# A change to a kernel

A Trainium2 kernel in raw Bass. Each change is traced through the code before it is run; then its result is given, and at the end why.

## The inputs

From the reference program:

~~~python
D_MODEL = 1024
BATCH = 1
SEQ = 256
DEPTH = 4
GRID_W = 64
CTX_LEN = 256
N_MIXERS = 3
EPS = 1e-6
NEG_INF = -1e30
ROPE_BASE = 10000.0
ADA_STD = 0.02
A_HEADS = 16
A_KV_HEADS = 4
A_HEAD_DIM = 64
A_WINDOW = 128
A_BLOCK = 128
A_WIDTH = A_HEADS * A_HEAD_DIM
A_KV_WIDTH = A_KV_HEADS * A_HEAD_DIM
A_IN = 2 * A_WIDTH + 2 * A_KV_WIDTH
B_HEADS = 8
B_NOPE = 128
B_ROPE = 64
B_VDIM = 128
B_Q_RANK = 256
B_KV_RANK = 128
B_BLOCK = 128
B_WIDTH = B_HEADS * B_VDIM
B_IN = B_Q_RANK + B_KV_RANK + B_ROPE + B_WIDTH
C_HEADS = 4
C_QK_DIM = 128
C_V_DIM = 256
C_QK_WIDTH = C_HEADS * C_QK_DIM
C_WIDTH = C_HEADS * C_V_DIM
C_CONV = 5
C_CHUNK = 128
C_IN = 2 * C_QK_WIDTH + 3 * C_WIDTH + 4 * C_HEADS
F_BIAS = 3.0
DEPTH_2 = 1
HEAD_DIM = 64
NSA_HEADS = 8
NSA_KV_GROUPS = 2
SWA_HEADS = 8
SWA_KV_GROUPS = 2
FOX_HEADS = 8
MIX_WIDTH = 8 * HEAD_DIM
N_BRANCH = 3
Q_BLOCK = 128
CMP_LEN = 32
CMP_STRIDE = 16
CMP_HIDDEN = 256
SLC_LEN = 64
SLC_TOPK = 8
NSA_WINDOW = 256
SWA_WINDOW = 128
def setup_inputs(seed=0):
    out = dict(first_inputs(seed))
    for name, value in second_inputs(seed + 1).items():
        if name != "x":
            out[name + "_2"] = value
    return out
def setup_inputs(seed=0):
    import zlib
    import numpy as np
    out = dict(_drawn_inputs(seed))
    spreads = {}
    factors = {'l0_sink': 8.0,
     'l1_g_qa': 3.462,
     'l3_sink': 8.0,
     'norm_mix_2': 3.319,
     'qk_gain_2': 5.247,
     'cmp_pos_2': 4.487,
     'sinks_2': 22.164,
     'conv_b_2': 6.197,
     'norm_ffn_2': 4.503}
    for name, (base, spread) in spreads.items():
        noise = np.random.default_rng([zlib.crc32(name.encode()), seed]).standard_normal(out[name].shape)
        drawn = base * np.exp(spread * noise) if base else spread * noise
        out[name] = jnp.asarray(drawn.astype(out[name].dtype))
    for name, factor in factors.items():
        out[name] = (out[name] * factor).astype(out[name].dtype)
    return out
~~~

## The kernel

This version passes the check below. Parts that the changes do not touch are left out, as marked.

~~~python
from contextlib import ExitStack
import numpy as np
import concourse.bass as bass
from concourse import mybir
F32 = mybir.dt.float32
R32 = mybir.dt.float32r
BF16 = mybir.dt.bfloat16
ACT = mybir.ActivationFunctionType
ALU = mybir.AluOpType
AX = mybir.AxisListType
NEG = -1.0e30
FLOOR = -3.0e38
# ... lines 13 to 16 left out
CT, LAT = 0, 1
# ... lines 18 to 22 left out
    def wait_ge(self, name, value):
        if self.seen.get(name, 0) < value:
            self.seen[name] = value
            self.e.wait_ge(self.sems[name], value)
# ... lines 27 to 36 left out
    def activation(self, *a, **k):
        return self.e.activation(*a, **k)
# ... lines 39 to 44 left out
    def scalar_tensor_tensor(self, *a, **k):
        return self.e.scalar_tensor_tensor(*a, **k)
# ... lines 47 to 60 left out
class Chunk:
    def __init__(self, job, k0, k1):
        self.job, self.k0, self.k1 = job, k0, k1
        self.raw = self.sem = self.nth = self.before = self.off = None
class Piece:
    def __init__(self, job, k0, k1):
        self.job, self.k0, self.k1 = job, k0, k1
# ... lines 68 to 94 left out
def job(key, name, c0, w, kt=8, r0=0, split=True, lead=()):
    return Job(key, [(0, name, lead, r0, c0, w)], kt, w, split)
def ada(l, part, j):
    return job(("ada", l, part, j), f"l{l}_w_ada", 1024 * part + 256 * j, 256, split=False)
def gate_jobs(l):
    return [ada(l, 2, j) for j in range(4)]
# ... lines 101 to 106 left out
def next_job(l, n):
    return [ada(l + 1, *NEXT[n])] if l < 3 else []
def plan_a(l):
    n = f"l{l}_w_in"
    jobs = [job(("k", l), n, 1024, 256), job(("v", l), n, 1280, 256)] + gate_jobs(l)
    for t in range(8):
        jobs += [job(("q", l, t), n, 128 * t, 128), job(("z", l, t), n, 1536 + 128 * t, 128)] + next_job(l, t)
    return jobs
def plan_b(l):
    n, u = f"l{l}_w_in", f"l{l}_w_uq"
    def z(h):
        return [job(("zb", h), n, 448 + 128 * h, 128)]
    def uq(p):
        c = 384 * p
        parts = [(0, u, (), 0, c + 128, 64), (64, u, (), 0, c + 320, 64), (128, u, (), 0, c, 128), (256, u, (), 0, c + 192, 128)]
# ... lines 122 to 128 stand in the diff
def plan_c(l):
    n = f"l{l}_w_in"
    jobs = []
    for b, (kind, j) in enumerate((("qkv", 0),) + BLOCKS_C):
        if kind == "qkv":
            jobs += [job(("qc", j), n, 128 * j, 128), job(("kc", j), n, 512 + 128 * j, 128), job(("vc", j), n, 1024 + 256 * j, 256)]
        else:
            jobs += [job(("oc", j), n, 2048 + 256 * j, 256), job(("zc", j), n, 3072 + 256 * j, 256)]
        if b == 0:
            jobs += gate_jobs(l) + [job(("gates",), n, 4096, 16)]
        jobs += next_job(l, b)
# ... lines 140 to 150 left out
def plan_2():
    j2 = lambda key, name, c0, w, **kw: job(key, name, c0, w, lead=0, **kw)
# ... lines 153 to 157 left out
    jobs = [p(512), p(768), p(1024), small, p(0), w1(0, 0), p(256), w1(0, 1), w1(1, 0), p(1816), w1(1, 1)]
# ... lines 159 to 171 left out
def plan():
    jobs = [ada(0, part, j) for part, j in NEXT]
    for l, mix in enumerate((plan_a, plan_b, plan_c, plan_a)):
        jobs += mix(l) + [job(("out", l, j), f"l{l}_w_out", 256 * j, 256) for j in range(4)]
# ... lines 176 to 193 left out
def chunks_before(slot):
    return 192 * slot // SLOTS_2
LAST_2 = [next(s for s in range(SLOTS_2) if chunks_before(s + 1) > 16 * x + 15) for x in range(12)]
SLOTS_B = 30
LAG_B = 2
# ... lines 199 to 205 stand in the diff
K_AT = {0: 0, 1: 4, 3: 12}
KL_AT = {0: 0, 1: 4, 3: 6}
V_AT = {0: 0, 1: 2, 2: 10, 3: 18}
Q_AT = {0: 0, 1: 8, 2: 12, 3: 20}
Z_AT = {0: 0, 1: 8, 2: 16, 3: 24}
ZZ_AT = {0: 0, 1: 8, 3: 16}
ROW_BANK = (0, 0, 4, 0)
SEMS = (
# ... lines 214 to 217 left out
    "hi", "lo", "ada", "ada_ev", "ada_col", "ada_dst", "gate_hi", "gate_lo", "gate_row", "gate_g",
# ... lines 219 to 222 left out
    "k_mm", "k_ev", "k_rope", "k_hi", "k_lo", "v_mm", "v_ev", "q_mm", "q_ev", "q_rope", "q_hi", "q_lo",
    "z_mm", "z_th", "z", "gf", "g_hi", "g", "band", "sink",
    "low_mm", "low_sq", "low_n", "low_t", "low_f", "low_hi", "low_lo", "pf",
# ... lines 226 to 231 left out
class Weights:
    def __init__(self, jobs, dram, areas, hi, lo, placed, spent):
        self.jobs = {j.key: j for j in jobs}
# ... lines 235 to 244 left out
        for j in jobs:
            if j.key[0] == "ada" and j.key[2] == 2:
                j.ring = 2
            elif j.key[0] == "ada" and j.key[1] == 0:
                j.ring = 1
            for c in j.chunks:
# ... lines 251 to 254 left out
                elif len(mine) >= n:
# ... lines 256 to 263 left out
            for x, p in enumerate(j.pieces):
# ... lines 265 to 270 left out
                p.before = [spent(held[-HELD].job.key)] if len(held) >= HELD else []
                held.append(p)
    def read_by(self, c, spent):
        if not c.job.split:
            return spent(c.job.key)
        return ("lo", max(p.n for p in c.job.pieces if p.k0 < c.k1) + 1)
    def first(self, key):
# ... lines 278 to 280 left out
class Net:
    def __init__(self, nc, ctx, ins, out):
# ... lines 283 to 285 left out
        self.Hh, self.Hl = sb("Hh", [128, 8, 512], R32), sb("Hl", [128, 8, 512], R32)
# ... lines 287 to 306 left out
        self.ps = [ctx.enter_context(nc.psum_tensor(f"ps{i}", [128, 512], F32)) for i in range(8)]
        self.S = {n: ctx.enter_context(nc.semaphore("s_" + n)) for n in SEMS}
# ... lines 309 to 318 left out
        jobs = plan()
# ... lines 320 to 333 left out
    def spent(self, key):
# ... lines 335 to 337 left out
        if kind in ("k", "v"):
            return ("k_mm", K_AT[key[1]] + 4) if kind == "k" else ("v_mm", V_AT[key[1]] + 2)
# ... lines 340 to 344 left out
        if kind in ("qa", "kva"):
            return ("low_mm", 3 if kind == "qa" else 4)
        if kind == "uq":
            return ("qn_mm", 2 * key[1] + 2)
        if kind == "ukv":
            return ("k_mm", K_AT[1] + 2 * key[1] + 2)
        if kind == "zb":
# ... lines 352 to 354 left out
        if kind in ("vc", "zc"):
            return (kind[0] + "_mm", (V_AT if kind == "vc" else Z_AT)[2] + 2 * key[1] + 2)
        if kind == "oc":
            return ("oc_mm", 2 * key[1] + 2)
        if kind == "gates":
# ... lines 360 to 369 left out
    def h_at(self, l, s, kp):
        return 8 * l + 4 * s + kp + 1
    def chunk_a(self, pe, key, k, c0, m, out, Hh, Hl, cols, kt=8):
        j = self.w.jobs[key]
        pe.wait_ge("lo", j.piece(k).n + 1)
        wh, wl = j.hi(k)[:, c0:c0 + m], j.lo(k)[:, c0:c0 + m]
        pe.matmul(out, wh, Hh[:, k, cols], start=k == 0, stop=False)
        pe.matmul(out, wh, Hl[:, k, cols], start=False, stop=False)
        return pe.matmul(out, wl, Hh[:, k, cols], start=False, stop=k == kt - 1)
    def chunk_b(self, pe, key, k, c0, n, out, Hh, Hl, t0, kt=8):
# ... lines 380 to 382 left out
        hh, hl = Hh[:, k, t0:t0 + 128], Hl[:, k, t0:t0 + 128]
# ... lines 384 to 386 left out
    def pe_cond(self, pe, key, bank, c0):
        j = self.w.jobs[key]
        for k in range(8):
# ... lines 390 to 392 left out
            mk = pe.matmul(self.ps[bank][q:q + 32, c0:c0 + 256], self.CS[:, k, :], j.raw(k), start=k < 4, stop=k >= 4)
        mk.then_inc(self.S["ada"], 1)
    def pe_cond_cols(self, pe, key, bank):
        n = self.w.col_n[key]
        pe.wait_ge("ada_ev", n + 1)
        for h in range(2):
            mk = pe.matmul(self.ps[bank][:, 256 + 2 * h:258 + 2 * h], self.adaS[:, n % 2, 128 * h:128 * h + 128], self.selB[:, :, 0],
                           start=True, stop=True)
        mk.then_inc(self.S["ada_col"], 1)
    def pe_gate_rows(self, pe, g, bank):
        pe.wait_ge("gate_lo", g + 1)
        for q in range(2):
            o = self.ps[bank][:, 256 * q:256 * q + 256]
# ... lines 406 to 408 left out
    def pe_gates(self, pe, l, x):
        if x < 4:
            if x > 1:
                pe.wait_ge("gate_lo", 4 * l + x - 1)
            if x == (1 if l in (0, 3) else 0):
                pe.wait_ge(*self.gate_bank_free(l))
            self.pe_cond(pe, ("ada", l, 2, x), 3 - x % 2, 0)
        if x > 0:
            if x > 2:
                pe.wait_ge("gate_g", 4 * l + x - 2)
            self.pe_gate_rows(pe, 4 * l + x - 1, ROW_BANK[l] + (x - 1) % 2)
# ... lines 420 to 447 left out
        ps, ident = self.ps, self.ident
# ... lines 449 to 466 left out
    def pe_layer_a(self, pe, l):
        S, ps, w = self.S, self.ps, self.w
# ... lines 469 to 471 left out
        for s in (CT, LAT):
            for t in range(2):
                for k in range(8):
                    pe.wait_ge("h", self.h_at(l, s, k // 2))
# ... lines 476 to 493 left out
        for slot in range(nu + lag + 6):
# ... lines 495 to 498 left out
            if slot < nu:
                which, k0, nk = (0 if 2 * j < per else 1), (16 // per) * j % 8, 16 // per
                key, bank = (("q", "z")[which], l, t), (7, 3)[which]
                if k0 == 0:
                    if which == 0:
                        pe.wait_ge("q_ev", Q_AT[l] + t)
                    else:
                        pe.wait_ge("z", ZZ_AT[l] + t)
# ... lines 507 to 520 left out
            if l == 0:
                x = step_at(slot, per, 0)
                if x is not None:
                    pe.wait_ge("v_ev", 2)
# ... lines 525 to 548 left out
    def pe_score_a(self, pe, l, u):
# ... lines 550 to 557 left out
        else:
            pe.wait_ge("gate_g", 4 * l + 4)
# ... lines 560 to 574 left out
    def pe_value_a(self, pe, l, p):
        V, PT = self.tiles_a()[3], self.att_tiles(l)[1]
# ... lines 577 to 585 left out
        pe.wait_ge("v_ev", V_AT[l] + 2)
# ... lines 587 to 634 left out
    def act_cast(self, act, upto):
        w = self.w
        while self.cast["act"] < upto:
            p = w.pieces[self.cast["act"]]
            c, cols = p.job.chunk(p.k0), (p.k1 - p.k0) * p.job.w
            for name, value in p.before:
                act.wait_ge(name, value)
            act.wait_ge(c.sem, 16 * c.nth)
            raw = c.raw[:, (p.k0 - c.k0) * p.job.w:(p.k1 - c.k0) * p.job.w]
            act.activation(p.hi[:, 0:cols], raw, ACT.Copy).then_inc(self.S["hi"], 1)
            self.cast["act"] += 1
    def dve_cast(self, v, upto):
        while self.cast["dve"] < upto:
            p = self.w.pieces[self.cast["dve"]]
            c, cols = p.job.chunk(p.k0), (p.k1 - p.k0) * p.job.w
            raw = c.raw[:, (p.k0 - c.k0) * p.job.w:(p.k1 - c.k0) * p.job.w]
            v.wait_ge("hi", p.n + 1)
            v.tensor_tensor(p.lo[:, 0:cols], raw, p.hi[:, 0:cols], ALU.subtract).then_inc(self.S["lo"], 1)
            self.cast["dve"] += 1
    def act_start(self, act):
        S, ps = self.S, self.ps
        act.dma_start(self.K[:, 0:384], self.ins["konst"][:, 0:384]).then_inc(S["ld_konst"], 16)
        act.wait_ge("cond_t", 1)
        act.activation(self.F(8576, 16), ps[0][:, 0:16], ACT.Tanh, scale=0.5).then_inc(S["cond_th"], 1)
# ... lines 659 to 672 left out
    def act_cond_ev(self, act, key, bank):
# ... lines 674 to 679 left out
        act.activation(self.adaS[:, n % 2, :], self.ps[bank][:, 0:256], ACT.Copy).then_inc(self.S["ada_ev"], 1)
# ... lines 681 to 688 left out
    def act_hf(self, act, l, s, kp):
        act.wait_ge("turned", self.h_at(l, s, kp))
        act.wait_ge("ada_dst", 8 * l + 2 * kp + 2)
        if kp == 3:
            act.wait_ge("h", self.h_at(l, s, 1))
        for h in range(2):
            kt = 2 * kp + h
            mk = act.activation(self.hf_tiles(l, s)[:, 1, h, :], self.ps[4 * s + kp][:, 256 * h:256 * h + 256], ACT.Identity,
                                scale=self.Ac[:, l % 2, kt, s:s + 1], bias=self.SHc[:, l % 2, kt, s:s + 1])
        mk.then_inc(self.S["hfa"], 1)
    def act_hh(self, act, l, s, kp):
        act.wait_ge(("hf", "hfa")[kp % 2], self.hf_at(l, s, kp))
        o = slice(256 * s, 256 * s + 256)
        act.activation(self.Hh[:, 2 * kp:2 * kp + 2, o], self.hf_tiles(l, s)[:, kp % 2], ACT.Copy).then_inc(self.S["hh"], 1)
# ... lines 703 to 717 left out
        S, a, n = self.S, l // 3, K_AT[l] + 2 * s + t
# ... lines 719 to 737 left out
    def act_layer_a(self, act, l):
        S, ps, w, a = self.S, self.ps, self.w, l // 3
# ... lines 740 to 762 left out
        for slot in range(nu + lag + 7):
# ... lines 764 to 767 left out
            if j == 0 and 0 < t <= 8:
# ... lines 769 to 773 left out
                act.activation(self.z_tile(l, t - 1), ps[3][:, 0:256 * len(streams)], ACT.Tanh, scale=0.5).then_inc(S["z_th"], 1)
# ... lines 775 to 802 left out
    def act_exp(self, act, l, u, sink=True):
# ... lines 804 to 808 left out
        act.activation(rows[:, 0:nk + sink], rows[:, 0:nk + sink], ACT.Exp, bias=st[:, 0:1], scale=-1.0, accum_out=st[:, 1:2]).then_inc(self.S["exp"], 1)
    def sink_n(self, l, u):
        return {0: 0, 3: 64, 4: 96 - 48}[l] + u
    def act_prob_ev(self, act, l, u):
        n, nk = UNIT_AT[l] + u, self.att_keys(l, u)
        PT, bank = self.att_tiles(l)[1], self.ps[2]
# ... lines 815 to 819 left out
        act.activation(PT[0:kw, n % ring, 0:nt, :], bank[0:kw, 0:128 * nt].rearrange("p (k q) -> p k q", k=nt), ACT.Copy).then_inc(self.S["prob_ev"], 1)
# ... lines 821 to 841 left out
    def v_mean(self, v, at, n, cnt):
        ss = self.st[:, at:at + n]
        v.tensor_scalar(ss, ss, 1.0 / cnt, EPS, ALU.mult, ALU.add).then_inc(self.S["ms"], 1)
# ... lines 845 to 862 left out
        mk = v.tensor_tensor(dst, pv, col(self.vc[f"l{l}_b_ada"] + 8 * part + 2 * j), ALU.add)
# ... lines 864 to 879 left out
    def v_hf(self, v, l, s, kp):
        v.wait_ge("turned", self.h_at(l, s, kp))
        v.wait_ge("ada_dst", 8 * l + 2 * kp + 2)
        if kp == 2:
            v.wait_ge("h", self.h_at(l, s, 0))
# ... lines 885 to 890 left out
    def v_hl(self, v, l, s, kp):
        if kp % 2 == 0:
            v.wait_ge("hf", self.hf_at(l, s, kp))
        v.wait_ge("hh", self.h_at(l, s, kp))
# ... lines 895 to 903 left out
    def v_gate_lo(self, v, l, x):
        v.wait_ge("gate_hi", 4 * l + x + 1)
        v.tensor_tensor(self.adaR[:, 1, :], self.ps[3 - x % 2][:, 0:256], self.adaR[:, 0, :],
                        ALU.subtract).then_inc(self.S["gate_lo"], 1)
    def v_gate_g(self, v, l, x):
        g = 4 * l + x
        v.wait_ge("gate_row", g + 1)
        v.wait_ge(f"ld_gate{g % 2}", 32 * (g // 2 + 1))
        bc = lambda a: a[:, g % 2, :].rearrange("p (a b) -> p a b", a=1).to_broadcast([128, 2, 256])
        G = self.G[:, :, 256 * x:256 * x + 256]
        v.step(v.tensor_tensor(G, self.ps[ROW_BANK[l] + x % 2][:, :].rearrange("p (a b) -> p a b", a=2), bc(self.bg), ALU.add))
        v.after()
        v.tensor_tensor(G, G, bc(self.gp), ALU.mult).then_inc(self.S["gate_g"], 1)
    def v_start(self, v):
        S, ps = self.S, self.ps
# ... lines 919 to 958 left out
    def v_values_a(self, v, l, s):
        v.wait_ge("v_mm", V_AT[l] + s + 1)
        v.tensor_copy(self.tiles_a()[3][:, 2 * s:2 * s + 2, :], self.ps[4 * s + 2][:, :].rearrange("p (i c) -> p i c", i=2)).then_inc(self.S["v_ev"], 1)
# ... lines 962 to 967 left out
    def v_layer_a(self, v, l):
        S, ps, w, a = self.S, self.ps, self.w, l // 3
# ... lines 970 to 979 left out
        self.v_gate_lo(v, l, 0)
        for t in range(2):
# ... lines 982 to 984 left out
            self.v_gate_lo(v, l, 1 + t)
            self.v_gate_g(v, l, t)
        self.dve_cast(v, w.first(("q", l, 0)) + 2)
        v.wait_ge("k_rope", 2 * a + 1)
        self.v_k(v, l, LAT, 0)
        self.v_gate_lo(v, l, 3)
        self.v_gate_g(v, l, 2)
        v.wait_ge("k_rope", 2 * a + 2)
        self.v_k(v, l, LAT, 1)
        self.dve_cast(v, w.first(("q", l, 0)) + 4)
        self.v_values_a(v, l, LAT)
        self.v_gate_g(v, l, 3)
        per, lag = 4 * len(streams), LAG_A[l]
        nu = 8 * per
        for slot in range(nu + lag + 8):
# ... lines 1000 to 1015 left out
            if j == 0 and 0 < t <= 8:
                v.wait_ge("z_th", Z_AT[l] + t)
                z = self.z_tile(l, t - 1)
                v.scalar_tensor_tensor(z, z, 1.0, ps[3][:, 0:256 * len(streams)], op0=ALU.add, op1=ALU.mult).then_inc(S["z"], 1)
# ... lines 1020 to 1026 left out
            if 0 <= u < nu and u % 4 == 3:
# ... lines 1028 to 1030 left out
                v.wait_ge("z", ZZ_AT[l] + t0 + 1)
                v.scalar_tensor_tensor(self.F(13312, 2, 256)[:, m % 2, :], ps[5 - u // 4 % 2][:, 0:256], 0.5,
                                       self.z_tile(l, t0)[:, 256 * (s0 if l == 0 else 0):][:, 0:256], op0=ALU.mult, op1=ALU.mult).then_inc(S["gf"], 1)
            self.dve_cast(v, min(w.first(("q", l, 0)) + 4 * slot // per + 5, w.end(("out", l, 1))))
# ... lines 1035 to 1041 left out
    def v_row_max_a(self, v, l, u):
# ... lines 1043 to 1051 left out
        v.tensor_tensor_reduce(rows, self.ps[u % 2][:, 0:nk], self.band[:, i, 0:nk], -1.0, self.sink[:, at:at + 1], ALU.add, ALU.min,
# ... lines 1053 to 1069 left out
    def v_out_mean(self, v, l, s, i):
# ... lines 1071 to 1073 left out
        v.step(v.tensor_reduce(self.st[:, at:at + 1], ss[:, s, i, :], AX.X, ALU.add))
        v.after()
        return self.v_mean(v, at, 1, D)
    def v_x_new(self, v, l, s, i, mean):
# ... lines 1078 to 1080 left out
        v.scalar_tensor_tensor(x, self.yg_tiles(s)[:, i, :], self.st[:, at:at + 1], x, op0=ALU.mult, op1=ALU.add).then_inc(self.S["x_new"], 1)
    def v_out(self, v, l):
        w = self.w
        for n in range(len(OUT_SEQ[l])):
# ... lines 1085 to 1087 left out
            if n == (3 if l < 3 else 0):
                self.dve_cast(v, w.end(("out", l, 2)))
            if n == (4 if l < 3 else 1):
                self.dve_cast(v, w.end(("out", l, 3)))
            if l == 3:
                self.v_out_3(v, n)
            if l < 3:
# ... lines 1095 to 1102 left out
                if n == 11:
                    self.dve_cast(v, w.end(("out", l, 3)) + 4)
                    self.v_xn(v, l + 1, CT, means)
                if n == 14:
                    self.dve_cast(v, w.end(("out", l, 3)) + 8)
# ... lines 1108 to 1119 left out
    def pool_gates(self, p, l):
        row = lambda a: a.rearrange("(a c) -> a c", a=1).to_broadcast([128, 256])
        for x in range(4):
            g = 4 * l + x
            if g > 1:
                p.wait_ge("gate_g", g - 1)
            p.dma_start(self.gp[:, g % 2, :], row(self.ins[f"l{l}_g_post"][256 * x:256 * x + 256])).then_inc(self.S[f"ld_gate{g % 2}"], 16)
            p.dma_start(self.bg[:, g % 2, :], row(self.ins[f"l{l}_b_ada"][2048 + 256 * x:2304 + 256 * x])).then_inc(self.S[f"ld_gate{g % 2}"], 16)
    def pool_layer_a(self, p, l):
# ... lines 1129 to 1131 left out
        for u in range(nu):
# ... lines 1133 to 1137 left out
            else:
                p.wait_ge("gate_g", 4 * l + 4)
# ... lines 1140 to 1153 left out
        S, i = self.S, self.ins
# ... lines 1155 to 1165 left out
    def tiles_b(self):
        return ((self.R(0, 2, 512), self.R(1024, 2, 512)), (self.R(2048, 1, 512), self.R(2560, 1, 512)), self.R(3072, 2, 512),
                self.R(4096, 2, 2, 512), self.F(6144, 2, 512), self.F(7168, 2, 512), self.F(8192, 2, 4, 128), self.F(9216, 2, 512))
    def low_tiles(self):
        return (self.F(6144, 2, 256), self.F(6656, 2, 192)), (self.F(7168, 2, 256), self.F(7680, 1, 256)), self.F(7936, 256)
    def low_st(self, s, x):
        return 40 + 4 * s + 2 * x
    def pe_low(self, pe, s, x):
        w = (256, 192)[x]
        for i in range(2):
            for k in range(8):
                pe.wait_ge("h", self.h_at(1, s, k // 2))
                mk = self.chunk_b(pe, (("qa",), ("kva",))[x], k, 0, w, self.ps[4 * s + x][:, w * i:w * i + w], self.Hh, self.Hl, 256 * s + 128 * i)
# ... lines 1179 to 1186 stand in the diff
                for kt in range(2):
                    mk = pe.transpose(out[:, 256 * kt + 128 * i:256 * kt + 128 * i + 128], nat[:, i, 128 * kt:128 * kt + 128], self.ident)
            else:
                pe.transpose(out[:, 128 * i:128 * i + 128], nat[:, i, 0:128], self.ident)
        if x == 1:
            for i in range(2):
                mk = pe.transpose(out[0:64, 256 + 128 * i:384 + 128 * i], nat[:, i, 128:192], self.ident)
# ... lines 1194 to 1205 stand in the diff
        S, ps = self.S, self.ps
        QA, KA = self.tiles_b()[0:2]
        self.pe_low(pe, CT, 0)
        self.pe_low(pe, CT, 1)
        self.pe_low_turn(pe, CT, 0)
        self.pe_low(pe, LAT, 0)
        self.pe_low_turn(pe, CT, 1)
# ... lines 1213 to 1225 stand in the diff
        self.pe_cond(pe, ("ada", l + 1) + NEXT[0], self.ada_bank_b(0), 0)
        for slot in range(SLOTS_B + 8):
            u = slot - LAG_B - 4
            if 0 <= u < 32:
# ... lines 1230 to 1233 left out
            for half in range(2):
                h = of_slot(at_z, slot - half, range(1, 8))
                if h is not None:
                    self.pe_z_b(pe, h, half)
            h = of_slot(at_q, slot)
# ... lines 1239 to 1245 stand in the diff
                        pe.wait_ge("low_lo", 3)
                        mk = self.chunk_a(pe, ("uq", h // 2), k, 0, 128, ps[7][:, :], *QA, every, kt=2)
                    mk.then_inc(S["q_mm"], 1)
                pe.wait_ge("k_ev", K_AT[1] + h)
                for k in range(2):
                    mk = self.chunk_a(pe, ("uq", h // 2), k, 128 + 128 * (h % 2), 128, ps[6][:, :], *QA, every, kt=2)
                mk.then_inc(S["qn_mm"], 1)
# ... lines 1253 to 1259 stand in the diff
                pe.wait_ge("qn_ev", h + 1)
                self.chunk_a(pe, ("ukv", h // 2), 0, 256 * (h % 2), 128, ps[6][:, :], *KA, every, kt=1).then_inc(S["k_mm"], 1)
            self.pe_out_early(pe, l, slot - SLOTS_B - 1, 6)
            u = slot - LAG_B
# ... lines 1264 to 1272 left out
    def pe_score_b(self, pe, l, u):
        QN, KN, KP, QP = self.tiles_b()[4], self.tiles_b()[5], self.tiles_b()[2], self.tiles_b()[3]
# ... lines 1275 to 1282 left out
        else:
            pe.wait_ge("gate_g", 8)
# ... lines 1285 to 1292 left out
    def pe_value_b(self, pe, l, u):
        V, PT = self.tiles_b()[6], self.att_tiles(l)[1]
        h, m, i, n, nt = u // 4, u // 2, u % 2, UNIT_AT[l] + u, self.att_keys(l, u) // 128
        pe.wait_ge("prob_ev", n + 1)
        pe.wait_ge("v_ev", V_AT[1] + h + 1)
        if m > 1:
            pe.wait_ge("gf", GF_AT[l] + m - 1)
        elif m == 1:
# ... lines 1301 to 1304 left out
    def act_low_sq(self, act, s, x):
# ... lines 1306 to 1310 left out
        for i in range(2):
            mk = act.activation(self.low_tiles()[0][x][:, i, 0:w], p[:, i, 0:w], ACT.Square, accum_out=self.st[:, at + i:at + i + 1])
        mk.then_inc(self.S["low_sq"], 1)
    def act_low_hi(self, act, s, x):
        o = slice(256 * s, 256 * s + 256)
        act.wait_ge("low_f", 2 * s + x + 1)
        act.activation(self.tiles_b()[x][0][:, :, o], self.low_tiles()[1][x][:, :, :], ACT.Copy).then_inc(self.S["low_hi"], 1)
        if x == 1:
            act.wait_ge("pf", s + 1)
            for r in (slice(0, 64), slice(64, 128)):
                mk = act.activation(self.tiles_b()[2][r, 0, o], self.low_tiles()[2][0:64, :], ACT.Copy)
            mk.then_inc(self.S["k_hi"], 1)
    def act_z_b(self, act, h):
# ... lines 1324 to 1330 stand in the diff
        _, _, _, QP, QN, KN, _, _ = self.tiles_b()
        qf = self.F(10240, 512)
        first = w.first(("zb", 0))
        self.act_square(act, l, LAT)
        self.act_low_sq(act, CT, 0)
        self.act_h(act, l, LAT)
        self.act_low_sq(act, CT, 1)
        self.act_low_hi(act, CT, 0)
# ... lines 1339 to 1354 stand in the diff
                self.act_prob_ev(act, l, u)
            if slot % 4 == 0 and slot < 32:
                self.act_cond_ev(act, ("ada", l + 1) + NEXT[slot // 4], self.ada_bank_b(slot // 4))
            h = of_slot(at_q, slot - 1)
            if h is not None:
# ... lines 1360 to 1362 left out
                act.activation(QN[:, h % 2, :], ps[6][:, :], ACT.Copy, scale=scale).then_inc(S["qn_ev"], 1)
                if h % 2 == 0:
                    act.wait_ge("q_mm", Q_AT[1] + h // 2 + 1)
                    act.wait_ge("q_lo", Q_AT[1] + h // 2)
                    act.activation(qf, ps[7][:, :], ACT.Copy, scale=scale).then_inc(S["q_ev"], 1)
# ... lines 1368 to 1382 left out
            if h is not None:
                self.act_z_b(act, h)
# ... lines 1385 to 1389 left out
            self.act_cast(act, first + CAST_B[min(slot, len(CAST_B) - 1)])
# ... lines 1391 to 1393 left out
    def v_low_n(self, v, s, x, mean):
        w, at, n = (256, 128)[x], self.low_st(s, x), 2 * s + x
        nat = self.low_tiles()[0][x]
        p = self.ps[4 * s + x][:, 0:(512, 384)[x]].rearrange("p (i c) -> p i c", i=2)
        if x == 1:
            v.tensor_copy(nat[:, :, 128:192], p[:, :, 128:192])
        v.wait_ge("rs", mean)
        for i in range(2):
            mk = v.tensor_scalar(nat[:, i, 0:w], p[:, i, 0:w], self.st[:, at + i:at + i + 1], None, ALU.mult)
        mk.then_inc(self.S["low_n"], 1)
    def v_low_mean(self, v, s, x):
# ... lines 1405 to 1411 stand in the diff
        if x == 1:
            pf = self.low_tiles()[2][0:64, :]
            v.wait_ge("k_lo", KL_AT[1] + s)
            mk = v.tensor_copy(pf, bank[0:64, 256:512])
            if s == LAT:
# ... lines 1417 to 1421 left out
        for kt in range((2, 1)[x]):
            mk = v.tensor_scalar(f[:, kt, :], bank[:, 256 * kt:256 * kt + 256], self.VC[:, g + kt:g + kt + 1], None, ALU.mult)
        mk.then_inc(self.S["low_f"], 1)
    def v_low_lo(self, v, s, x):
        o = slice(256 * s, 256 * s + 256)
        (hi, lo), f = self.tiles_b()[x], self.low_tiles()[1][x]
        v.wait_ge("low_f", 2 * s + x + 1)
        v.wait_ge("low_hi", 2 * s + x + 1)
        v.tensor_tensor(lo[:, :, o], f[:, :, :], hi[:, :, o], ALU.subtract).then_inc(self.S["low_lo"], 1)
        if x == 1:
            KP, pf = self.tiles_b()[2], self.low_tiles()[2]
            v.wait_ge("pf", s + 1)
            v.wait_ge("k_hi", KL_AT[1] + s + 1)
            for r in (slice(0, 64), slice(64, 128)):
                mk = v.tensor_tensor(KP[r, 1, o], pf[0:64, :], KP[0:64, 0, o], ALU.subtract)
            mk.then_inc(self.S["k_lo"], 1)
# ... lines 1438 to 1444 stand in the diff
        qf, gf, tmp = self.F(10240, 512), self.F(10752, 256), self.F(11008, 256)
        first = w.first(("zb", 0))
        self.v_lat_x(v, l)
        mean = self.v_low_mean(v, CT, 0)
        self.v_hf(v, l, LAT, 0)
# ... lines 1450 to 1455 left out
        self.v_low_f(v, CT, 0)
        self.v_low_n(v, CT, 1, mean)
        self.v_low_lo(v, CT, 0)
        mean = self.v_low_mean(v, LAT, 0)
        self.v_low_f(v, CT, 1)
# ... lines 1461 to 1483 stand in the diff
                self.v_row_max_b(v, l, u)
            u = slot - LAG_B - 2
            if 0 <= u < 32:
                self.v_prob(v, l, u)
# ... lines 1488 to 1490 left out
            if h is not None:
                self.v_z_b(v, h)
# ... lines 1493 to 1505 left out
            self.dve_cast(v, first + CAST_B[min(slot, len(CAST_B) - 1)])
# ... lines 1507 to 1515 left out
            if h is not None:
                v.wait_ge("v_mm", V_AT[1] + h + 1)
                if h > 1:
                    v.wait_ge("value", PAIR_AT[l] + 4 * (h - 1))
                v.tensor_copy(V[:, h % 2], ps[1][:, :].rearrange("p (t c) -> p t c", t=4)).then_inc(S["v_ev"], 1)
            u = slot - LAG_B - 4
            if u >= 0 and u % 2 == 1 and u < 32:
                h, s, m = u // 4, u // 2 % 2, u // 2
                v.wait_ge("value", PAIR_AT[l] + u + 1)
                v.wait_ge("z", ZZ_AT[1] + h + 1)
# ... lines 1526 to 1555 left out
    def pe_tile_c(self, pe, key, bank, s, i):
        for k in range(8):
            pe.wait_ge("h", self.h_at(2, s, k // 2))
            mk = self.chunk_b(pe, key, k, 0, 256, self.ps[bank][:, 256 * i:256 * i + 256], self.Hh, self.Hl, 256 * s + 128 * i)
        return mk
    def pe_block_c(self, pe, slot):
        S = self.S
        (kind, j), r = BLOCKS_C[slot // 8 + 1], slot % 8
        if kind == "qkv" and r < 4:
            x, bank = r // 2, 4 + r // 2
            if r % 2 == 0:
                if j == 1:
                    pe.wait_ge("gate_g", 12)
# ... lines 1569 to 1572 left out
            for k in range(4 * (r % 2), 4 * (r % 2) + 4):
                mk = self.chunk_a(pe, (("qc", "kc")[x], j), k, 0, 128, self.ps[bank][:, :], self.Hh, self.Hl, slice(0, 512))
# ... lines 1575 to 1578 left out
        if kind == "qkv":
            if i == 0:
                pe.wait_ge("v_ev", V_AT[2] + (2 if j == 1 else 2 * j - 1 + s))
# ... lines 1582 to 1588 left out
        elif r < 4:
# ... lines 1590 to 1595 left out
        else:
            if i == 0:
                pe.wait_ge("v_ev", V_AT[2] + (5 + s if j == 0 else 7 + s))
# ... lines 1599 to 1602 left out
    def pe_layer_c(self, pe, l):
        S, ps, ident = self.S, self.ps, self.ident
        H = (self.Hh, self.Hl)
        for s in (CT, LAT):
            o = slice(256 * s, 256 * s + 256)
            for x in range(2):
                for k in range(8):
                    pe.wait_ge("h", self.h_at(l, s, k // 2))
                    mk = self.chunk_a(pe, (("qc", "kc")[x], 0), k, 0, 128, ps[x][:, o], *H, o)
                if s == LAT:
                    mk.then_inc(S["q_mm"], 1)
            if s == LAT:
                for k in range(8):
                    mk = self.chunk_a(pe, ("gates",), k, 0, 16, ps[7][0:16, :], *H, slice(0, 512))
                mk.then_inc(S["mg_pe"], 1)
                self.pe_gates(pe, l, 0)
            for i in range(2):
# ... lines 1620 to 1622 left out
                elif s == CT:
                    self.pe_turn(pe, l, LAT, self.xn_tiles(l, LAT))
                if s == LAT:
                    self.pe_gates(pe, l, 1 + i)
        self.pe_gates(pe, l, 3)
        self.pe_gates(pe, l, 4)
# ... lines 1629 to 1667 left out
    def pe_cell(self, pe, h, c):
        S, ps, ident = self.S, self.ps, self.ident
# ... lines 1670 to 1692 left out
        if c >= 4:
# ... lines 1694 to 1703 left out
            if p < 3:
                pe.wait_ge("ke", h + 1)
                pe.wait_ge("cs", m)
                pe.wait_ge("v_ev", V_AT[2] + 2 * h + 2)
# ... lines 1708 to 1721 left out
    def act_y(self, act, j, x):
# ... lines 1723 to 1726 left out
        act.activation(self.F(4112, 512), self.conv_bank(j, x)[:, :], ACT.Copy, scale=self.conv_c(j, x)(2)).then_inc(self.S["q_ev"], 1)
    def act_y_th(self, act, j, x):
# ... lines 1729 to 1731 left out
        act.activation(self.F(4624, 512), self.F(4112, 512), ACT.Tanh, scale=0.5).then_inc(self.S["q_hi"], 1)
# ... lines 1733 to 1744 left out
    def v_qk(self, v, j, x):
# ... lines 1746 to 1749 left out
        v.scalar_tensor_tensor(self.tiles_c(j)[x], self.F(4624, 512), 1.0, self.F(4112, 512), op0=ALU.add, op1=ALU.mult).then_inc(self.S["q_lo"], 1)
    def act_v_c(self, act, j, s):
# ... lines 1752 to 1756 left out
        bank = self.ps[(2, 6)[s] if j == 0 else 6 + s]
        act.activation(self.tiles_c(j)[2][:, 2 * s:2 * s + 2, 0:256], bank[:, :].rearrange("p (i v) -> p i v", i=2), ACT.Copy).then_inc(self.S["v_ev"], 1)
    def act_th_c(self, act, j, s, z):
        th = self.F((12224, 13760)[s], 512)
        if z:
            act.wait_ge("z_mm", Z_AT[2] + 2 * j + s + 1)
            act.wait_ge("oc_sq", 2 * j + s + 1)
            act.activation(th, self.ps[6 + s][:, :], ACT.Tanh, scale=0.5).then_inc(self.S["z_th"], 1)
# ... lines 1765 to 1768 left out
        act.activation(th, self.ps[4 + s][:, :], ACT.Tanh, scale=0.5).then_inc(self.S["oc_th"], 1)
# ... lines 1770 to 1782 left out
    def act_layer_c(self, act, l):
        S, ps, w = self.S, self.ps, self.w
# ... lines 1785 to 1811 left out
        for slot in range(-8, 4 * CELL + 8):
# ... lines 1813 to 1815 left out
            if 0 <= slot < 4 * CELL:
# ... lines 1817 to 1826 left out
                if c >= 6:
# ... lines 1828 to 1831 left out
                    act.activation(IT[:, d, 0:257], ps[0][:, 0:257], ACT.Copy, scale=AC[:, q, row:row + 1]).then_inc(S["it"], 1)
# ... lines 1833 to 1870 left out
    def nat(self, a, s):
# ... lines 1872 to 1917 left out
    def v_step_c(self, v, h, c):
        S, ps = self.S, self.ps
# ... lines 1920 to 1923 left out
        if p < 3:
# ... lines 1925 to 1929 left out
            else:
                v.wait_ge("cs", m - 1)
                v.wait_ge("inter", m - 2)
                v.scalar_tensor_tensor(new, old, AL[:, 4 * d + h, q:q + 1], ps[1][:, 0:257], op0=ALU.mult, op1=ALU.add).then_inc(S["cs"], 1)
# ... lines 1934 to 1978 left out
    def v_oc(self, v, j, s):
# ... lines 1980 to 1982 left out
        v.scalar_tensor_tensor(hs, th[:, :, :], 1.0, hs, op0=ALU.add, op1=ALU.mult).then_inc(self.S["oc_hs"], 1)
    def v_zc(self, v, j, s, mean):
        hs, th, zz = self.hs_tile(j, s), self.F((12224, 13760)[s], 2, 256), self.F(12736, 2, 256)
        v.wait_ge("z_th", Z_AT[2] + 2 * j + s + 1)
# ... lines 1987 to 2072 left out
    def pool_layer_c(self, p, l):
        GT, IG, FG, T1, CM, PM, BN, AN, MN, RM, RG = self.gate_tiles()
        p.wait_ge("h", self.h_at(l, LAT, 3))
# ... lines 2076 to 2093 left out
        S = self.S
# ... lines 2095 to 2100 left out
        S = self.S
# ... lines 2102 to 2111 left out
    def pe_vecs2(self, pe):
# ... lines 2113 to 2116 left out
        pe.wait_ge("v_ev", V_AT[3] + 2)
# ... lines 2118 to 2198 left out
    def pe_turn_2(self, pe, i, at, first, banks, before):
        xn = self.F(11264, 2, D) if first else self.F(4096, 2, D)
        pe.wait_ge("xn", at + i + 1)
        for kp in range(4):
# ... lines 2203 to 2205 left out
            else:
                pe.wait_ge("h", (32 if first else 40) + kp + 1)
# ... lines 2208 to 2295 left out
        S, w = self.S, self.w
# ... lines 2297 to 2348 left out
    def pe_chunk_2(self, pe, x, r):
        key, n = self.job_2(x)
        bank = 6 + n % 2
# ... lines 2352 to 2360 left out
        mk = self.chunk_a(pe, key, k, 128 * f, 128, self.ps[bank][:, 256 * f:256 * f + 256], self.Hh, self.Hl, slice(256, 512))
# ... lines 2362 to 2387 left out
    def pe_value_2(self, pe, p):
        br, t, i, kind, nk, _ = self.unit_2(2 * p)
        n, g, nt, at = 4 * br + t, t // 2, max(1, nk // 128), UNIT_AT[4] + 2 * p
        first, last = kind in (0, 3, 4), kind in (2, 3, 4)
# ... lines 2392 to 2449 left out
        S = self.S
# ... lines 2451 to 2532 left out
    def act_head_ev(self, act, y):
# ... lines 2534 to 2542 left out
        act.activation(dst, self.ps[3][:, :].rearrange("p (a t) -> p a t", a=2), ACT.Copy, scale=self.gain_2(gain)).then_inc(self.S["hd_ev"], 1)
    def act_hid(self, act, w, part):
        S = self.S
# ... lines 2546 to 2553 left out
    def act_second(self, act):
        S, w = self.S, self.w
# ... lines 2556 to 2567 left out
        act.activation(GS, self.ps[2][:, 0:64].rearrange("p (i g) -> p i g", i=2)[:, :, 0:24], ACT.Tanh, scale=0.5).then_inc(S["mg_a"], 1)
# ... lines 2569 to 2591 left out
        act.activation(self.tile_2("KC"), self.ps[0][:, 256:320].rearrange("p (g n) -> p g n", g=2), ACT.Copy, scale=self.gain_2(7)).then_inc(S["hid_a"], 1)
        self.act_hid(act, 1, 0)
        self.act_hid(act, 1, 1)
        for slot in range(SLOTS_2 + 1):
# ... lines 2596 to 2603 left out
            for x in self.tails_2(slot, 1):
# ... lines 2605 to 2608 left out
                else:
                    act.wait_ge("mgate_mm", x - 7)
                    act.wait_ge("hd_t", 5)
                    act.activation(self.tile_2("MG")[:, 2 * x - 16:2 * x - 14, :], self.ps[6 + x % 2][:, :].rearrange("p (a t) -> p a t", a=2), ACT.Tanh,
                                   scale=0.5).then_inc(S["mgate"], 1)
# ... lines 2614 to 2635 left out
    def act_merge(self, act):
        S, w = self.S, self.w
        TH, ACC, MTh = self.tile_2("TH"), self.tile_2("ACC"), self.tile_2("MTh")
        for x, (kind, d, n) in enumerate(ITEMS_2):
            self.act_cast(act, self.castable(self.cast["act"], 999, **self.merge_done(x)))
            if kind == "merge":
# ... lines 2642 to 2645 left out
                act.activation(TH[:, m % 2], self.item_bank(x)[:, :], ACT.Tanh, scale=0.5).then_inc(S["mgate"], 1)
            elif n == 2:
                act.wait_ge("br", 3 * d + 3)
                act.activation(MTh[:, 2 * d:2 * d + 2, :], ACC[:, d % 2].rearrange("p (a t) -> p a t", a=2), ACT.Copy, scale=0.5).then_inc(S["mt_hi"], 1)
# ... lines 2650 to 2661 left out
        S, w, Y = self.S, self.w, self.tile_2("Y")
# ... lines 2663 to 2753 left out
        S = self.S
# ... lines 2755 to 2775 left out
    def v_hid_mean(self, v):
# ... lines 2777 to 2780 left out
        v.tensor_scalar(ss, ss, 1.0 / 64, EPS, ALU.mult, ALU.add).then_inc(self.S["ms"], 1)
# ... lines 2782 to 2791 left out
        S, w = self.S, self.w
# ... lines 2793 to 2854 left out
        mk = v.tensor_tensor_reduce(self.att_tiles(4)[0][:, n % 4, 0:nk], self.score_bank_2(u)[:, 0:nk], mask, -1.0,
                                    self.tile_2("SK")[:, h:h + 1] if br == 1 else -FLOOR, ALU.add, ALU.min, st)
# ... lines 2857 to 2874 left out
    def v_merge(self, v):
        S = self.S
        TH, ACC, TMP, MG = (self.tile_2(n) for n in ("TH", "ACC", "TMP", "MG"))
        MTh, MTl = self.tile_2("MTh"), self.tile_2("MTl")
        two = lambda a: a.rearrange("p (a t) -> p a t", a=2)
        for x, (kind, d, n) in enumerate(ITEMS_2):
            self.dve_cast(v, self.castable(self.cast["dve"], 999, **self.merge_done(x)))
            if kind == "branch":
                k, m = 3 * d + n, self.merges_before(x) - 1
                th = MG[:, 2 * k:2 * k + 2, :] if k < 4 else two(TH[:, m % 2])
                bank, acc = two(self.item_bank(x)[:, :]), two(ACC[:, d % 2])
                v.wait_ge("br_mm", k + 1)
                v.wait_ge("mgate", k + 1)
                if n == 0:
                    v.scalar_tensor_tensor(acc, th, 1.0, bank, op0=ALU.add, op1=ALU.mult).then_inc(S["br"], 1)
                else:
# ... lines 2891 to 2893 left out
                    v.tensor_tensor(acc, acc, two(TMP), ALU.add).then_inc(S["br"], 1)
# ... lines 2895 to 2899 left out
        for n, (_, j, i) in enumerate(LONE):
# ... lines 2901 to 2903 left out
            v.tensor_tensor(xs, xs, self.ps[(4, 5, 0, 2)[n % 4]][:, 0:256], ALU.add).then_inc(S["x_new"], 1)
# ... lines 2905 to 2913 left out
    def v_ffn(self, v):
        S, Y = self.S, self.tile_2("Y")
# ... lines 2916 to 2938 left out
        for hf in range(2):
            for i in range(2):
                xs = self.X[:, 2 + i, 512 * hf:512 * hf + 512]
                v.wait_ge(*(("out", 65 + hf) if i == 0 else ("down", 21 + hf)))
                v.tensor_tensor(xs, xs, self.ps[2 * i + hf][:, :], ALU.add).then_inc(S["x_new"], 1)
# ... lines 2944 to 2960 left out
    def sp_all(self, sp):
        S, w, ins = self.S, self.w, self.ins
# ... lines 2963 to 2980 left out
        sp.wait_ge("gate_g", 16)
# ... lines 2982 to 3036 left out
def packed(ins):
    a = {k: np.asarray(v) for k, v in ins.items()}
    r = lambda x: x.reshape(-1, 128)
    first = [r(a[f"l{l}_g_pre"]) for l in range(4)] + [r(a[n]) for n in ("l1_g_qa", "l1_g_kva", "l2_g_head", "l2_conv")]
# ... lines 3041 to 3121 left out
~~~

## The check

Each version is built for the chip and then run in the instruction-level simulator with its race detector on. The run must end, and the outputs must be finite and agree with the reference within bounds. A version can fail by a data race, a semaphore race, a deadlock, NaN or inf, wrong values, a read of memory that it has not written, or a refusal by the build. The simulator fills memory that was never written with NaN and refuses most reads of bytes that still belong to an earlier tile.

## Change 1, to the kernel above

~~~diff
--- before.py
+++ after.py
@@ -122,7 +122,8 @@
         return [Job(("uq", p), parts, 2, 384)]
     def ukv(p):
         return [job(("ukv", p), f"l{l}_w_ukv", 512 * p, 512, kt=1)]
-    jobs = [job(("qa",), n, 0, 256), job(("kva",), n, 256, 192)] + gate_jobs(l) + z(0) + next_job(l, 0) + uq(0) + ukv(0)
+    gates = gate_jobs(l)
+    jobs = [job(("qa",), n, 0, 256), job(("kva",), n, 256, 192)] + gates[:2] + z(0) + gates[2:] + next_job(l, 0) + uq(0) + ukv(0)
     jobs += z(1) + uq(1) + ukv(1) + next_job(l, 1) + z(2) + z(3) + next_job(l, 2) + uq(2) + next_job(l, 3) + ukv(2)
     jobs += z(4) + z(5) + next_job(l, 4) + uq(3) + ukv(3) + next_job(l, 5) + z(6) + z(7) + next_job(l, 6) + next_job(l, 7)
     return jobs
@@ -199,7 +200,7 @@
 def at_q(h):
     return 4 * h - 2 if h > 0 else 0
 def at_z(h):
-    return 4 * h
+    return 4 * h if h > 1 else 0
 def of_slot(at, slot, heads=range(8)):
     return next((h for h in heads if at(h) == slot), None)
 CAST_B = (7, 8, 9, 10, 11, 12, 13, 14, 15, 15, 15, 16, 17, 18, 19, 20, 21, 22, 22, 24, 24, 25, 26, 27, 28, 28, 28, 29, 31, 32, 33, 34, 35, 36)
@@ -1179,8 +1180,12 @@
             if s == CT and x == 1 and i == 0:
                 self.pe_turn(pe, 1, LAT, self.xn_tiles(1, LAT))
         mk.then_inc(self.S["low_mm"], 1)
+    def low_turn_bank(self, s, x):
+        return self.ps[4 * s + 2 + x if 2 * s + x < 3 else 4]
+    def z_bank_b(self, h):
+        return self.ps[3 if h > 0 else 7]
     def pe_low_turn(self, pe, s, x):
-        nat, out = self.low_tiles()[0][x], self.ps[4 * s + 2 + x]
+        nat, out = self.low_tiles()[0][x], self.low_turn_bank(s, x)
         pe.wait_ge("low_n", 2 * s + x + 1)
         for i in range(2):
             if x == 0:
@@ -1194,12 +1199,13 @@
         mk.then_inc(self.S["low_t"], 1)
     def pe_z_b(self, pe, h, half):
         if half == 0:
-            if h == 0:
+            if h == 1:
                 pe.wait_ge("gate_lo", 8)
-            else:
+            elif h > 1:
                 pe.wait_ge("z", ZZ_AT[1] + h)
         for k in range(4 * half, 4 * half + 4):
-            mk = self.chunk_a(pe, ("zb", h), k, 0, 128, self.ps[3][:, :], self.Hh, self.Hl, slice(0, 512))
+            pe.wait_ge("h", self.h_at(1, LAT, k // 2))
+            mk = self.chunk_a(pe, ("zb", h), k, 0, 128, self.z_bank_b(h)[:, :], self.Hh, self.Hl, slice(0, 512))
         if half == 1:
             mk.then_inc(self.S["z_mm"], 1)
     def pe_layer_b(self, pe, l):
@@ -1213,13 +1219,12 @@
         self.pe_gates(pe, l, 0)
         self.pe_low(pe, LAT, 1)
         self.pe_gates(pe, l, 1)
+        self.pe_z_b(pe, 0, 0)
         self.pe_low_turn(pe, LAT, 0)
-        self.pe_gates(pe, l, 2)
+        self.pe_z_b(pe, 0, 1)
         self.pe_low_turn(pe, LAT, 1)
-        self.pe_gates(pe, l, 3)
-        self.pe_z_b(pe, 0, 0)
-        self.pe_gates(pe, l, 4)
-        self.pe_z_b(pe, 0, 1)
+        for x in range(2, 5):
+            self.pe_gates(pe, l, x)
         u0, every = UNIT_AT[l], slice(0, 512)
         pe.wait_ge("low_hi", 4)
         pe.wait_ge("ada_dst", 16)
@@ -1239,7 +1244,7 @@
             if h is not None:
                 if h % 2 == 0:
                     if h == 0:
-                        pe.wait_ge("low_f", 4)
+                        pe.wait_ge("z", ZZ_AT[1] + 1)
                     else:
                         pe.wait_ge("ada_dst", 17 + (slot - 1) // 4)
                     for k in range(2):
@@ -1253,7 +1258,10 @@
             h = of_slot(at_q, slot - 1)
             if h is not None:
                 pe.wait_ge("low_lo", 4)
-                pe.wait_ge("v_ev", V_AT[1] + h)
+                if h == 0:
+                    pe.wait_ge("gate_g", 8)
+                else:
+                    pe.wait_ge("v_ev", V_AT[1] + h)
                 for t in range(4):
                     mk = self.chunk_b(pe, ("ukv", h // 2), 0, 256 * (h % 2) + 128, 128, ps[1][:, 128 * t:128 * t + 128], *KA, 128 * t, kt=1)
                 mk.then_inc(S["v_mm"], 1)
@@ -1324,7 +1332,7 @@
         act.wait_ge("z_mm", Z_AT[1] + h + 1)
         if h > 1:
             act.wait_ge("gf", GF_AT[1] + 2 * (h - 1))
-        act.activation(self.tiles_b()[7][:, h % 2, :], self.ps[3][:, :], ACT.Tanh, scale=0.5).then_inc(self.S["z_th"], 1)
+        act.activation(self.tiles_b()[7][:, h % 2, :], self.z_bank_b(h)[:, :], ACT.Tanh, scale=0.5).then_inc(self.S["z_th"], 1)
     def act_layer_b(self, act, l):
         S, ps, w = self.S, self.ps, self.w
         scale = float(192.0 ** -0.5)
@@ -1339,16 +1347,17 @@
         self.act_low_sq(act, LAT, 0)
         self.act_low_hi(act, CT, 1)
         self.act_gate_hi(act, l, 0)
+        self.act_cast(act, first + 2)
         self.act_low_sq(act, LAT, 1)
-        self.act_cast(act, first + 2)
         self.act_gate_hi(act, l, 1)
+        self.act_cast(act, first + 4)
         self.act_low_hi(act, LAT, 0)
+        self.act_z_b(act, 0)
         self.act_gate_hi(act, l, 2)
         self.act_low_hi(act, LAT, 1)
+        self.act_cast(act, first + 5)
         self.act_gate_hi(act, l, 3)
-        self.act_cast(act, first + 4)
-        self.act_z_b(act, 0)
-        self.act_cast(act, first + 5)
+        self.act_cast(act, first + 7)
         for slot in range(SLOTS_B + 9):
             u = slot - LAG_B - 3
             if 0 <= u < 32:
@@ -1405,7 +1414,7 @@
         v.wait_ge("low_sq", 2 * s + x + 1)
         return self.v_mean(v, self.low_st(s, x), 2, (256, 128)[x])
     def v_low_f(self, v, s, x):
-        n, bank, f = 2 * s + x, self.ps[4 * s + 2 + x], self.low_tiles()[1][x]
+        n, bank, f = 2 * s + x, self.low_turn_bank(s, x), self.low_tiles()[1][x]
         v.wait_ge("low_t", n + 1)
         if s == LAT:
             v.wait_ge("low_lo", x + 1)
@@ -1438,7 +1447,7 @@
     def v_z_b(self, v, h):
         v.wait_ge("z_th", Z_AT[1] + h + 1)
         z = self.tiles_b()[7][:, h % 2, :]
-        v.scalar_tensor_tensor(z, z, 1.0, self.ps[3][:, :], op0=ALU.add, op1=ALU.mult).then_inc(self.S["z"], 1)
+        v.scalar_tensor_tensor(z, z, 1.0, self.z_bank_b(h)[:, :], op0=ALU.add, op1=ALU.mult).then_inc(self.S["z"], 1)
     def v_layer_b(self, v, l):
         S, ps, w = self.S, self.ps, self.w
         _, _, _, QP, _, _, V, ZT = self.tiles_b()
@@ -1461,23 +1470,24 @@
         self.v_low_n(v, LAT, 0, mean)
         self.v_low_lo(v, CT, 1)
         self.v_gate_lo(v, l, 0)
+        self.dve_cast(v, first + 2)
         mean = self.v_low_mean(v, LAT, 1)
-        self.dve_cast(v, first + 2)
+        self.v_gate_lo(v, l, 1)
         self.v_low_n(v, LAT, 1, mean)
-        self.v_gate_lo(v, l, 1)
+        self.v_gate_g(v, l, 0)
+        self.dve_cast(v, first + 4)
         self.v_low_f(v, LAT, 0)
-        self.v_gate_g(v, l, 0)
         self.v_low_lo(v, LAT, 0)
         self.v_gate_lo(v, l, 2)
         self.v_low_f(v, LAT, 1)
+        self.v_low_lo(v, LAT, 1)
+        self.v_z_b(v, 0)
         self.v_gate_g(v, l, 1)
+        self.dve_cast(v, first + 5)
         self.v_gate_lo(v, l, 3)
-        self.v_low_lo(v, LAT, 1)
         self.v_gate_g(v, l, 2)
-        self.dve_cast(v, first + 4)
-        self.v_z_b(v, 0)
+        self.dve_cast(v, first + 7)
         self.v_gate_g(v, l, 3)
-        self.dve_cast(v, first + 5)
         for slot in range(SLOTS_B + 10):
             u = slot - LAG_B - 1
             if 0 <= u < 32:
~~~

### Trace

1. Hunks in order.
 - Plan: gate jobs 2 and 3 of layer 1 move behind z(0).
 - `at_z`: head 1 moves from slot 4 to slot 0.
 - New `low_turn_bank`: turn (LAT,1) goes from ps[7] to ps[4]. New `z_bank_b`: z(0) goes from ps[3] to ps[7].
 - `pe_z_b`: the `gate_lo` 8 wait belongs to h=1, h=0 has none, and waits on `h` are added.
 - PE prologue: z(0) is placed around turn (LAT,0), with gates 2 to 4 last.
 - The q wait for h=0 is `z` ZZ_AT[1]+1 = 9 in place of `low_f` 4. The v matmul for h=0 waits `gate_g` 8.
 - ACT and DVE read the new banks, reorder their prologues, and cast up to first+7 before the loop.

2. Plan. `j.ring = 2` covers layer 1's gate jobs, and ada jobs have no split pieces, so the cast order stays z(0), uq(0), ukv(0), z(1). Is a load starved? Even if ring 2 had one area, gate 3's load would wait for nothing later than cond 2. That sits on PE behind z(0) and the turns, and these need only z(0)'s casts, loaded earlier. The uq load behind gate 3 is then released. The areas of ring 0 are left out; their relative order is unchanged.

3. Bank 4. `pe_low(LAT,0)` writes ps[4]; `low_sq` and `low_n` 3 read it. Turn (LAT,1) waits `low_n` 2*1+1+1 = 4, a later increment on the strict FIFO DVE, and `low_n` is itself behind `low_sq`. So ps[4] is free. Its new reader `v_low_f(LAT,1)` uses `low_turn_bank` and waits `low_t` 4. Later PE work is behind `low_hi` 4, which follows `low_f` 4. All CT and (LAT,0) turns keep banks 2, 3 and 6.

4. Bank 7. `pe_turn` put kp=3 of LAT in ps[7], and `act_hf` reads it. Is z(0)'s first matmul, with only `h_at(1,LAT,0)` = 13, too early? `pe_low(LAT,0)` already waited `h_at(1,LAT,3)` = 16 on the same engine, so the reader is done. Turn (LAT,1) no longer writes there. ACT then reads ps[7] after `z_mm`, and DVE after `z_th`. The next printed writer is q(0), which waits `z` 9, after both reads. For a hidden `ada_bank_b(0)`, PE has passed `gate_lo` 8 in gates(4), and DVE issues `v_z_b(v, 0)` before `v_gate_lo(v, l, 3)`, so z(0) is finished for any bank there too.

5. Banks 3 and 2. Conds use 3,2,3,2. Cond 2 waits `gate_lo` 5 and cond 3 waits 6, each after the previous occupant is read. The first cond keeps `gate_bank_free(1)`, whose body is left out; its CT low_f reads were not moved. z(1) in ps[3] waits `gate_lo` 8, past the last bank 3 read (value 7). z(2) waits `z` 8+2 = 10, which is z(1) finished.

6. Banks 0 and 1. ROW_BANK[1] is 0, so rows go to 0,1,0,1. Row 0 waits `gate_lo` 5, which follows `low_n` 1 and 2 on DVE. Row 2 waits `gate_g` 5 and row 3 waits 6. v(0) writes ps[1] at slot 1: after row 3 this needs `gate_g` 8, and that is exactly the added wait. `v_ev` V_AT[1]+0 = 2 was layer 0's total, so dropping it for h=0 loses nothing; ps[1]'s layer 1 readers before it are covered by 8.

7. Does the prologue lock up? PE: cond 0, low (LAT,1), cond 1, row 0, z half, turn, z half, turn, gates 2, 3, 4.
 - DVE gate_lo 0 (5) needs ACT gate_hi 0, which needs only cond 0. ACT casts first+2, DVE follows. The pieces' `before` is `spent` of an older job; for qa or kva that is low_mm 3 or 4, reached by PE without these casts.
 - ACT low_sq 4, gate_hi 1, cast first+4. DVE mean, gate_lo 1 (6), low_n 4, gate_g 0 (5), cast first+4, low_f 3. PE's turn (LAT,0) needs low_n 3 and z half 0 needs z(0)'s lo pieces: both exist.
 - ACT low_hi 3, z_b(0) on z_mm 9, gate_hi 2. PE reaches cond 2 with low_n 4 and gate_lo 5. DVE low_lo 3, gate_lo 2 (7), low_f 4; ACT low_hi 4; DVE low_lo 4, z (9), gate_g 1 (6), cast first+5.
 - PE cond 3 needs gate_lo 6, row 2 needs gate_g 5 and gate_lo 7. ACT gate_hi 3, DVE gate_lo 8, PE row 3 with gate_g 6. DVE gate_g 2, cast first+7, gate_g 3 (8). No cycle in the printed waits.

8. Does cast first+7 need something later? If z(1)'s load waited for the `ada` job of NEXT[0], PE reaches that cond after `low_hi` 4 and gate_lo 8, both ahead of this cast on ACT and DVE. So it would be released.
 The earlier uq cast at first+4 would hang only if its area were the one next_job(l,0) holds. The ring size is left out, and nothing printed shows this.

9. SBUF. ZT is F(9216,2,512), up to 10240; low tiles end at 8192. `z_mm` 9 follows `h` 16, so the LAT hf tiles have been consumed wherever they lie. nat[1] is rewritten for LAT after `v_low_f(v, CT, 1)` waited `low_t` 2. The f tile at 7680 is guarded by `low_lo` 2.
 ZT[1] for h=1 has no previous layer 1 head, and h=2 waits `gf`.

10. Loop. Slot 0: z(1) half 0 (z(0) excluded by `range(1, 8)`), then q(0), qn(0). Slot 1: z(1) half 1, v(0), k(0). z(1)'s lo pieces, up to first+7, are ready. Slot 4 has no z; slots 8 and 9 run z(2); slots 28 and 29 run z(7), inside the loop.
 ACT and DVE pick their head on left-out lines. z(1) now meets head 0's q work in a slot; could ACT wait there for DVE work behind `v_z_b(1)`? PE's z(1) needs neither, and no printed wait forms such a ring.

11. Operands. TensorE writes fp32 [128,512] in one bank, the z scalar_tensor_tensor has one PSUM input, and ACT reads PSUM. `first_mm` on z(0) clears only bank 7's bits, and no other group is open there. Turn (LAT,0) interleaves with the open z(0) group but lies in bank 6. All legal by the Trainium skill's PSUM page.

12. The riskiest new access is v(0) into ps[1] after the moved gate rows, closed by `pe.wait_ge("gate_g", 8)`. Next is q(0) over z(0) in ps[7], closed by the `z` 9 wait. Residual risk is a ring or slot order on left-out lines. The forecast is a pass.

Verdict before the run: it passes the check (chance of passing: 81 in 100).

### Result

The version passed the check.

## Why change 1 passed

A near version failed with a data race:

~~~text
PsumBankConflict: PSUM bank conflict (core 0): PE WRITE(ps1) and the earlier DVE READ(ps1) both use PSUM bank 1, partitions 0-31, and nothing orders them: the earlier instruction is DVE instruction #607 and engine PE is only synchronized with DVE instructions through #606.
Prior Instruction I-16311 : DVE TensorTensor wait:S[s_ld_gate1]>=128 out=[dt.float32@s_G_set+768:[[2048, 128], [1024, 2], [1, 256]]] in=[dt.float32@ps1_set:[[512, 128], [1, 512]], dt.float32@s_bg_set+256:[[512, 128], [0, 2], [1, 256]]] op=AluOpType.add  update:S[s_dve]++1
[cut]
~~~

From that version to this one:

~~~diff
--- before.py
+++ after.py
@@ -1259,5 +1259,8 @@
             if h is not None:
                 pe.wait_ge("low_lo", 4)
-                pe.wait_ge("v_ev", V_AT[1] + h)
+                if h == 0:
+                    pe.wait_ge("gate_g", 8)
+                else:
+                    pe.wait_ge("v_ev", V_AT[1] + h)
                 for t in range(4):
                     mk = self.chunk_b(pe, ("ukv", h // 2), 0, 256 * (h % 2) + 128, 128, ps[1][:, 128 * t:128 * t + 128], *KA, 128 * t, kt=1)
~~~

The weakest place is bank 1 when head 0's value matmul first writes it. Gate row 3 also lies there, since `ROW_BANK[l] + x % 2` is 0 + 1, and DVE's `v_gate_g(v, l, 3)` reads it. `pe.wait_ge("gate_g", 8)` orders the two, because gate_g reaches 4·1+3+1 = 8 only after that read.

The near version waited there for `v_ev` at V_AT[1]+0 = 2, a value already reached in layer 0. Its message names DVE #607 with `s_ld_gate1 >= 128` (32·(7//2+1), so g = 7) and output offset 768 (x = 3). That is gate 3's add reading ps1. PE was synchronized only through #606, likely the last lo cast of `self.dve_cast(v, first + 7)`, issued just before it.

The old kernel used the same `v_ev` wait. It issued `v_gate_g(v, l, 3)` before `self.dve_cast(v, first + 5)`. The piece waited on by the ukv matmul was likely cast there, so the "lo" wait covered the read by accident. The change moves the casts ahead of that gate. The deciding rule, that PE and DVE need an order on one bank, comes from the message and agrees with the Trainium skill's PSUM page, under which an actual overlap on a chip raises PSUM_COLLISION.

The trace in hindsight. Step 6 decided it: gate row 3 sits in ps[1], and v(0) needs gate_g 8 before overwriting it. The near version's message confirms that exact pair. The recount holds: gate_lo 5 to 8, gate_g 5, 6 and 8, z 9 and 10, h 13 and 16, z_mm 9. 

The trace did not say why the old `v_ev` wait had sufficed, namely the cast order. Steps 2, 7 and 8 rested on left-out ring sizes and `before` entries. Step 5 rested on the unseen `gate_bank_free`, and step 10 on unseen piece sizes and slot lines. The pass settles their doubts about a hang in the simulator. It does not settle chip timing (not run).

To carry over. When weight casts move ahead of another read on the same engine, check whether a later PE write relied on a cast's semaphore to order it after that read. If so, look for an explicit wait on the reader's own semaphore, at a value not already reached in an earlier layer.
